# A change to a kernel

A Trainium2 kernel in raw Bass. Each change is traced through the code before it is run; then its result is given, and at the end why.

## The inputs

From the reference program:

~~~python
D_MODEL = 1024
BATCH = 1
SEQ = 2048
DEPTH = 1
DEC_BATCH = 1
DEC_SEQ = 64
PAST_LEN = 128
CHUNK = 64
MIX_WIDTH = D_MODEL
ATTN_WIDTH = MIX_WIDTH // 2
POOL_WIDTH = MIX_WIDTH - ATTN_WIDTH
HEAD_DIM = 64
N_HEADS = ATTN_WIDTH // HEAD_DIM
POOL_WINDOWS = (2, 4, 8, 16)
N_POOL_GROUPS = len(POOL_WINDOWS)
POOL_GROUP = POOL_WIDTH // N_POOL_GROUPS
POOL_HIST = max(POOL_WINDOWS) - 1
Q_BLOCK = 128
EPS = 1e-6
IN_COLS = 4 * ATTN_WIDTH + N_HEADS + 2 * POOL_WIDTH
kernel_name = "fox_pool_hybrid_stream_step"
_drawn_inputs = setup_inputs
def setup_inputs(seed: int = 0) -> dict:
    key = jax.random.key(seed)
    ks = jax.random.split(key, 20)
    f32 = jnp.float32
    D = D_MODEL
    nrm = lambda k, s: jax.random.normal(k, s, f32)
    return {
        "x_prompt": nrm(ks[0], (BATCH, SEQ, D)),
        "x_sample": nrm(ks[1], (DEC_BATCH, DEC_SEQ, D)),
        "c_prompt": nrm(ks[2], (BATCH, D)),
        "c_sample": nrm(ks[3], (DEC_BATCH, D)),
        "cache_k": nrm(ks[4], (DEPTH, DEC_BATCH, PAST_LEN, N_HEADS, HEAD_DIM)),
        "cache_v": nrm(ks[5], (DEPTH, DEC_BATCH, PAST_LEN, N_HEADS, HEAD_DIM)),
        "cache_logf": jax.nn.log_sigmoid(nrm(ks[6], (DEPTH, DEC_BATCH, PAST_LEN, N_HEADS)) + 2.0),
        "state_pool": nrm(ks[7], (DEPTH, DEC_BATCH, POOL_HIST, POOL_WIDTH)),
        "norm_g": 1.0 + 0.05 * nrm(ks[8], (DEPTH, D)),
        "w_ada": 0.3 * D ** -0.5 * nrm(ks[9], (DEPTH, D, 3 * D)),
        "b_ada": 0.02 * nrm(ks[10], (DEPTH, 3 * D)),
        "w_in": D ** -0.5 * nrm(ks[11], (DEPTH, D, IN_COLS)),
        "b_f": 0.1 * nrm(ks[12], (DEPTH, N_HEADS)),
        "w_pool": POOL_GROUP ** -0.5 * nrm(ks[13], (DEPTH, N_POOL_GROUPS, POOL_GROUP, POOL_GROUP)),
        "pool_scale": 1.0 + 0.1 * nrm(ks[14], (DEPTH, POOL_WIDTH)),
        "w_out": MIX_WIDTH ** -0.5 * nrm(ks[15], (DEPTH, MIX_WIDTH, D)),
        "final_g": 1.0 + 0.05 * nrm(ks[16], (D,)),
    }
def setup_inputs(seed=0):
    import zlib
    import numpy as np
    out = dict(_drawn_inputs(seed))
    spreads = {}
    factors = {'cache_k': 8.0, 'cache_v': 8.0, 'cache_logf': 8.0, 'state_pool': 8.0, 'pool_scale': 7.873}
    for name, (base, spread) in spreads.items():
        noise = np.random.default_rng([zlib.crc32(name.encode()), seed]).standard_normal(out[name].shape)
        drawn = base * np.exp(spread * noise) if base else spread * noise
        out[name] = __import__('jax').numpy.asarray(drawn.astype(out[name].dtype))
    for name, factor in factors.items():
        out[name] = (out[name] * factor).astype(out[name].dtype)
    return out
~~~

## The kernel

This version passes the check below. Parts that the changes do not touch are left out, as marked.

~~~python
from contextlib import ExitStack
import concourse.bass as bass
from concourse import mybir
F32 = mybir.dt.float32
F32R = mybir.dt.float32r
BF16 = mybir.dt.bfloat16
ALU = mybir.AluOpType
ACT = mybir.ActivationFunctionType
AX = mybir.AxisListType.X
P = 128
D = 1024
KT = D // P
SEQ = 2048
DEC = 64
PAST = 128
HEADS = 8
DH = 64
PAIRS = HEADS // 2
GROUPS = 4
WINDOWS = (2, 4, 8, 16)
HIST = 15
A = 512
T = SEQ + DEC
TC = T + PAST
NQ = SEQ // P
EPS = 1e-6
SCALE = 1.0 / 8.0
MASKED = -1e30
CHUNKS = [(0, 512), (512, 512), (1024, 512), (1536, 288), (1824, 288)]
NCH = len(CHUNKS)
COL_Q, COL_K, COL_V, COL_AG, COL_F = 0, A, 2 * A, 3 * A, 4 * A
COL_U = COL_F + HEADS
COL_PG = COL_U + A
ROW_CP, ROW_CS, ROW_G, ROW_B, ROW_PS, NROWS = 0, 8, 16, 24, 48, 52
class Scope(ExitStack):
    def __init__(self, nc, tag):
        super().__init__()
        self.nc, self.tag = nc, tag
    def sb(self, name, shape, dt=F32):
        return self.enter_context(self.nc.sbuf_tensor(f"{self.tag}_{name}", shape, dt))
    def ps(self, name, shape, dt=F32):
        return self.enter_context(self.nc.psum_tensor(f"{self.tag}_{name}", shape, dt))
    def sem(self, name):
        return self.enter_context(self.nc.semaphore(f"{self.tag}_{name}"))
def raw(x):
    return x.bitcast(F32)
class Tile:
    def __init__(self, n, kind, g):
        self.n, self.kind, self.g = n, kind, g
        base = {"K": COL_K, "Q": COL_Q, "U": COL_U, "PG": COL_PG, "AG": COL_AG}[kind]
        self.col = base + g * P
        self.split = kind in ("K", "Q")
class Chunk:
    def __init__(self, i, tile, c):
        self.i, self.tile, self.c = i, tile, c
        self.c0, self.n = CHUNKS[c]
class Use:
    def __init__(self, j, slots):
        self.j, self.slot, self.turn = j, j % slots, j // slots
TILE_ORDER = ([("K", 0), ("Q", 0)] + [(kind, g) for g in range(GROUPS) for kind in ("U", "PG")]
              + [(kind, g) for g in range(1, PAIRS) for kind in ("Q", "K")] + [("AG", g) for g in range(PAIRS)])
TILES = [Tile(n, kind, g) for n, (kind, g) in enumerate(TILE_ORDER)]
TILE_CHUNKS = [Chunk(NCH * t.n + c, t, c) for t in TILES for c in range(NCH)]
NT = NQ + 1
PARTS = [(p * 512, 512) for p in range(4)] + [(SEQ, DEC)]
NP = len(PARTS)
U_DEC = HIST + SEQ
U_ALL = U_DEC + HIST + DEC
ACC_RING, M_RING, F_RING, ROW_RING, HL_RING, D_RING = 5, 3, 2, 2, 2, 2
# ... lines 70 to 96 left out
PROJECT_EVENTS = project_events()
def uses(kinds, slots):
    found = [(kind, x) for kind, x in PROJECT_EVENTS if kinds(kind, x)]
    return {(kind, x.i if isinstance(x, Chunk) else x): Use(j, slots) for j, (kind, x) in enumerate(found)}
def chunk_in(kinds):
    return lambda kind, x: kind == "chunk" and x.tile.kind in kinds
M_USES = uses(lambda kind, x: kind in ("cache", "state", "f_sum", "f_turn", "k_rows", "mix", "tails"), M_RING)
F_EV = {}
# ... lines 105 to 110 left out
F_USES = {key: Use(j, F_RING) for key, j in F_EV.items()}
HL_EV = {}
# ... lines 113 to 119 left out
HL_USES = {key: Use(j, HL_RING) for key, j in HL_EV.items()}
ROW_EV = {}
# ... lines 122 to 124 left out
ROW_USES = {key: Use(j, ROW_RING) for key, j in ROW_EV.items()}
SPLIT_CHUNKS = [ch.i for ch in TILE_CHUNKS if ch.tile.split]
PLAIN_CHUNKS = [ch.i for ch in TILE_CHUNKS if not ch.tile.split]
K_CHUNKS = [ch.i for ch in TILE_CHUNKS if ch.tile.kind == "K"]
def stage_project(nc, io, keep, dram):
    ODD = [1.0 / n for n in (15, 13, 11, 9, 7, 5, 3)]
    NM = NT * HEADS
    VC = A + HEADS
    HALF = A // 2
    V_HALF = ((0, HALF + HEADS), (HALF + HEADS, VC))
    GATE_AT = 3
    with Scope(nc, "prj") as s:
# ... lines 137 to 141 left out
        st = s.sb("st", [P, 6, NT])
# ... lines 143 to 151 left out
        one = s.sb("one", [P, P])
# ... lines 153 to 213 left out
        cols, ident = keep["cols"], keep["ident"]
# ... lines 215 to 221 left out
        pair = sc[:, :].rearrange("p (w k) -> p k w", w=2)
        win = io["w_in"][0].rearrange("(k p) n -> p k n", p=P)
        wada = io["w_ada"][0].rearrange("(k p) n -> p k n", p=P)
        GATE_SLOT = (GATE_AT + 2) % 2
        ITEMS = NT + 1
        block = s.enter_context(nc.Block())
        def rows_of(t):
            return DEC if t == NQ else P
        def token_rows(name, t):
            return io[f"{name}_prompt"][0, 0, t * P:(t + 1) * P] if t < NQ else io[f"{name}_sample"][0, 0]
        def turn_slot(t):
            return t % 2 if t < GATE_AT + 2 else (t + 1) % 2
        def v_slot(t):
            return (t + 1) % 2
        def v_uses(t):
            return (t + 1) // 2
        def split_slots(t, even):
            v = vs[:, v_slot(t), :, :].rearrange("p (a g e) c -> p a g e c", a=2, e=2)
            return (v[:, :, :, 0, 0:DH], v[:, :, :, 1, DH:P]) if even else (v[:, :, :, 0, DH:P], v[:, :, :, 1, 0:DH])
        def heads(x):
            v = x.rearrange("p a (g e d) -> p a g e d", e=2, d=DH)
            return v[:, :, :, 0, :], v[:, :, :, 1, :]
        def v_full_of(t):
            return vf[:, v_slot(t), :].rearrange("p (a c) -> p a c", a=2)
        def u_pieces(c0, n):
            prompt = min(n, max(0, SEQ - c0))
            pieces = [(HIST + c0, 0, prompt)] if prompt else []
            return pieces + ([(U_DEC + HIST + c0 + prompt - SEQ, prompt, n - prompt)] if prompt < n else [])
        def k_blocks(ch):
            end = min(ch.n, SEQ - ch.c0)
            blocks = [(o, min(P, end - o)) for o in range(0, end, P)]
            return blocks + ([(end, ch.n - end)] if end < ch.n else [])
        def k_groups(ch):
            blocks = k_blocks(ch)
            whole = sum(1 for o, n in blocks if n == P)
            return [(0, P, whole)] + [(b, n, 1) for b, (o, n) in enumerate(blocks) if n < P]
        def k_dst(ch, b, n, count):
            off, _ = k_blocks(ch)[b]
            tok, ch_cols = ch.c0 + off, slice(ch.tile.g * 2, ch.tile.g * 2 + 2)
            if tok >= SEQ:
                return io["k_sample"][0, 0, tok - SEQ:tok - SEQ + n, ch_cols, :].rearrange("(b q) h d -> q b (h d)", b=1)
            return io["k_prompt"][0, 0, tok:tok + n * count, ch_cols, :].rearrange("(b q) h d -> q b (h d)", b=count)
        def row_dmas(key):
            kind, x = key
            return {"k_rows": len(k_groups(TILE_CHUNKS[x])) if kind == "k_rows" else 0, "z": 0, "tails": 1}[kind]
        def row_free(key):
            use = ROW_USES[key]
            return 16 * sum(row_dmas(k) for k, v in ROW_USES.items() if v.slot == use.slot and v.j < use.j)
        def row_z(key):
            before = [k for k, v in ROW_USES.items() if v.j == ROW_USES[key].j - ROW_RING and k[0] == "z"]
            return before[0][1][0] * NP + before[0][1][1] + 1 if before else 0
        def of_ags(use):
            return 16 * sum(1 for k, v in F_USES.items() if v.slot == use.slot and v.j < use.j
                            and k not in ("cache", "state") and TILE_CHUNKS[k].tile.kind == "AG")
        def of_before(use):
            return next((k for k, v in F_USES.items() if v.j == use.j - F_RING), None)
        def m_wait(eng, sem, key, ahead):
            eng.wait_ge(sem, M_USES[key].j + ahead)
        def store_v(sp, t):
            n, b = rows_of(t), v_slot(t)
            sp.wait_ge(vf_ok, t + 1)
            sp.dma_start(token_rows("v", t).rearrange("s h d -> s (h d)"), vf[0:n, b, :]).then_inc(v_out[b], 16)
            sp.wait_ge(vlo_ok, t + 2)
            sp.dma_start(dram["v"][t, 0:n, :], raw(vs[0:n, b, :, :]).rearrange("p h c -> p (h c)")).then_inc(vs_out[b], 16)
        def load_weights(sp, n):
            if n >= 1:
                sp.wait_ge(wt_lo, n)
            else:
                sp.wait_ge(xn_ok, NT)
            sp.dma_start(wraw[:, :, :], win[:, :, TILES[n].col:TILES[n].col + P]).then_inc(wt_in, 16)
        def store_chunk(sp, ch):
            t, cs = ch.tile, slice(ch.c0, ch.c0 + ch.n)
            if t.split:
                use = HL_USES[ch.i]
                name = "k" if t.kind == "K" else "q"
                sp.wait_ge(free_d, SPLIT_CHUNKS.index(ch.i) + 1)
                sp.dma_start(dram[name][t.g, 0, :, cs], raw(ohi[use.slot][:, 0:ch.n])).then_inc(hl_out[use.slot], 16)
                sp.dma_start(dram[name][t.g, 1, :, cs], raw(olo[use.slot][:, 0:ch.n])).then_inc(hl_out[use.slot], 16)
            elif t.kind == "AG":
                use = F_USES[ch.i]
                sp.wait_ge(free_a, PLAIN_CHUNKS.index(ch.i) + 1)
                sp.dma_start(dram["ag"][t.g, :, cs], of[use.slot][:, 0:ch.n]).then_inc(of_out[use.slot], 16)
# ... lines 304 to 393 left out
        def _(pool):
            pool.memset(ident[:, :], 0.0).then_inc(const, 1)
            pool.memset(keep["mask"][:, :], 0.0).then_inc(const, 1)
            pool.memset(one[:, :], 1.0).then_inc(const, 1)
            pool.wait_ge(const, 3)
            pool.affine_select(out=ident[:, :], in_=ident[:, :], compare_op=ALU.not_equal, fill=1.0, base=0,
                               pattern=[[-1, P]], channel_multiplier=1).then_inc(const, 1)
            pool.affine_select(out=keep["mask"][:, :], in_=keep["mask"][:, :], compare_op=ALU.is_ge, fill=MASKED,
                               base=0, pattern=[[-1, P]], channel_multiplier=1).then_inc(const, 1)
            pool.affine_select(out=tri[:, :], in_=one[:, :], compare_op=ALU.is_ge, fill=0.0,
                               base=0, pattern=[[1, P]], channel_multiplier=-1).then_inc(const, 1)
            pool.wait_ge(const, 6)
            pool.tensor_copy(keep["identb"][:, :], ident[:, :]).then_inc(const, 1)
            pool.memset(fx[:, :, :], 0.0).then_inc(fill, 1)
            for g, w in enumerate(WINDOWS):
                for t in range(HIST + 1):
                    pool.memset(early[:, g, t:t + 1], w / min(t + 1, w)).then_inc(early_ok, 1)
            for t in range(NT):
                n = rows_of(t)
                pool.wait_ge(hi_ok, t + 1)
                pool.tensor_tensor(hlo[:, :, t * P:t * P + n], hf[:, t % 2, :].rearrange("p (k c) -> p k c", k=KT)[:, :, 0:n],
                                   raw(hhi[:, :, t * P:t * P + n]), ALU.subtract).then_inc(lo_ok, 1)
            for t in TILES:
                pool.wait_ge(wt_hi, t.n + 1)
                pool.tensor_tensor(wlo[t.n % 2][:, :, :], wraw[:, :, :], raw(whi[t.n % 2][:, :, :]),
                                   ALU.subtract).then_inc(wt_lo, 1)
        @block.tensor
        def _(pe):
            def turn(t):
                n, b = rows_of(t), turn_slot(t)
                pe.wait_ge(xn_ok, t + 1)
                if t == GATE_AT + 2:
                    pe.wait_ge(hf_ok, KT * t)
                elif t == GATE_AT + 3:
                    pe.wait_ge(g_ok, 2)
                elif t >= 2:
                    pe.wait_ge(hf_ok, KT * (t - 1))
                for k in range(KT):
                    mm = pe.transpose(xps[b][:, k * P:k * P + n], xn[0:n, t % 2, k * P:(k + 1) * P], ident[0:n, 0:n])
                mm.then_inc(xturn, 1)
            def gate():
                pe.wait_ge(g_in, 64)
                pe.wait_ge(hf_ok, KT * (GATE_AT + 1))
                for n in range(2):
                    for k in range(KT):
                        mm = pe.matmul(xps[GATE_SLOT][0:2, n * 512:(n + 1) * 512], pair[:, k, :], graw[:, k, n * 512:(n + 1) * 512],
                                       start=(k == 0), stop=(k == KT - 1))
                mm.then_inc(g_full, 1)
            def value(t):
                n = rows_of(t)
                pe.wait_ge(lo_ok, t + 1)
                if t >= 2:
                    pe.wait_ge(vlo_ok, t)
# ... lines 447 to 477 left out
            for kind, x in PROJECT_EVENTS:
# ... lines 479 to 512 left out
                elif kind == "f_sum":
                    pe.wait_ge(f_ok, 2)
                    NF = NQ * HEADS
# ... lines 516 to 544 left out
        def _(act):
            def load_x(t):
                if t >= NT:
                    return
                n = rows_of(t)
                if t >= 2:
                    act.wait_ge(xn_ok, t - 1)
                src = io["x_prompt"][0, t * P:(t + 1) * P, :] if t < NQ else io["x_sample"][0]
                act.dma_start(xt[0:n, t % 2, :], src).then_inc(x_in[t % 2], 16)
            def square(t):
                n = rows_of(t)
                act.wait_ge(x_in[t % 2], 16 * (t // 2 + 1))
                if t >= 1:
                    act.wait_ge(sq, t)
                act.activation(junk[0:n, :], xt[0:n, t % 2, :], ACT.Square, accum_out=st[0:n, 0, t:t + 1]).then_inc(sq, 1)
            def root(t):
                n = rows_of(t)
                act.wait_ge(var, 2 * t + 2)
                act.activation(st[0:n, 3, t:t + 1], st[0:n, 2, t:t + 1], ACT.Sqrt).then_inc(rs, 1)
            def norm(t):
                n = rows_of(t)
                if t >= 2:
                    act.wait_ge(xturn, t - 1)
                act.wait_ge(nr, 3 * t + 3)
                act.activation(xn[0:n, t % 2, :], xt[0:n, t % 2, :], ACT.Copy, scale=st[0:n, 5, t:t + 1]).then_inc(xn_ok, 1)
                load_x(t + 2)
            def high(t):
                n = rows_of(t)
                act.wait_ge(hf_ok, KT * (t + 1))
                if t == KT:
                    act.wait_ge(g_out, 16)
                act.activation(hhi[:, :, t * P:t * P + n], hf[:, t % 2, :].rearrange("p (k c) -> p k c", k=KT)[:, :, 0:n],
                               ACT.Copy).then_inc(hi_ok, 1)
            def values(t):
                n, b = rows_of(t), v_slot(t)
                if t >= 0:
                    src = vps[t % 2][0:n, :, 0:HALF]
                    act.wait_ge(v_full, t + 1)
                    if t >= 1:
                        act.wait_ge(v_out[b], 16 * (v_uses(t) - (b == 0)))
                    act.activation(v_full_of(t)[0:n], src, ACT.Copy).then_inc(vf_ok, 1)
                else:
                    act.wait_ge(cv_in, 16)
# ... lines 588 to 593 left out
            def weights(n):
                act.wait_ge(wt_in, 16 * (n + 1))
                if n >= 2:
                    act.wait_ge(full, NCH * (n - 1))
                act.activation(whi[n % 2][:, :, :], wraw[:, :, :], ACT.Copy).then_inc(wt_hi, 1)
            load_x(0)
            load_x(1)
            act.wait_ge(cols_ok, 1)
            act.activation(sc[:, :], cols[:, ROW_CP:ROW_CP + 2 * KT], ACT.Silu).then_inc(silu_ok, 1)
            for t in range(2):
                square(t)
# ... lines 605 to 608 left out
            for k in range(KT):
                if k % 4 == 0:
                    act.wait_ge(vw_in[k // 4], 48)
                act.activation(vhi_w[:, k, :], vraw[:, k, :], ACT.Copy).then_inc(w_hi, 1)
            act.wait_ge(m_full, 1)
            for n in range(2):
                act.activation(mrow[:, n * 512:(n + 1) * 512], ada[n][0:2, :], ACT.Copy).then_inc(m_row, 1)
            norm(2)
            square(3)
# ... lines 618 to 634 left out
            for kind, x in PROJECT_EVENTS:
                if kind == "weights":
                    weights(x)
                elif kind == "chunk":
# ... lines 639 to 649 left out
                    if t.kind == "K":
                        act.activation(of[use.slot][:, 0:x.n], src, ACT.Copy).then_inc(kf_ok, 1)
                    elif t.kind == "AG":
                        act.activation(of[use.slot][:, 0:x.n], src, ACT.Silu).then_inc(free_a, 1)
# ... lines 654 to 665 left out
                    if t.split:
                        use = HL_USES[x.i]
                        if use.turn:
                            act.wait_ge(hl_out[use.slot], 32 * use.turn)
                        act.activation(ohi[use.slot][:, 0:x.n], src, ACT.Copy, scale=SCALE if t.kind == "Q" else 1.0).then_inc(split_hi, 1)
                elif kind == "cache":
                    use = HL_USES["cache"]
                    m_wait(act, m_done, ("cache", 0), 1)
                    if use.turn:
                        act.wait_ge(hl_out[use.slot], 32 * use.turn)
                    act.activation(ohi[use.slot][:, :], mps[M_USES["cache", 0].slot][:, :], ACT.Copy).then_inc(z_hi, 1)
                elif kind == "f_turn":
                    m_wait(act, m_done, ("f_turn", 0), 1)
                    act.wait_ge(v_out[0], 16 * (NT // 2))
                    bank = mps[M_USES["f_turn", 0].slot]
                    act.activation(fhi[:, 0, :], bank[:, 0:P], ACT.Copy).then_inc(f_hi, 1)
                    act.activation(fhi[0:2 * HEADS, 1, :], bank[0:2 * HEADS, P:2 * P], ACT.Copy).then_inc(f_hi, 1)
                elif kind == "z":
                    use, w = HL_USES[x], PARTS[x[1]][1]
                    m_wait(act, m_free, ("mix", x), 1)
                    act.wait_ge(hl_out[use.slot], 32 * use.turn)
                    act.activation(ohi[use.slot][:, 0:w], row[ROW_USES["z", x].slot][:, 0:w], ACT.Copy).then_inc(z_hi, 1)
        @block.vector
        def _(dve):
            def stats(t):
                n = rows_of(t)
                r = [st[0:n, i, t:t + 1] for i in range(6)]
                dve.wait_ge(sq, t + 1)
                dve.tensor_scalar(r[1], r[0], 1.0 / D, EPS, ALU.mult, ALU.add).then_inc(var, 1)
                dve.wait_ge(var, 2 * t + 1)
                dve.reciprocal(r[2], r[1]).then_inc(var, 1)
                dve.wait_ge(rs, t + 1)
                dve.tensor_scalar(r[4], r[3], r[3], r[1], ALU.mult, ALU.mult).then_inc(nr, 1)
                dve.wait_ge(nr, 3 * t + 1)
                dve.tensor_scalar(r[5], r[4], -0.5, 1.5, ALU.mult, ALU.add).then_inc(nr, 1)
                dve.wait_ge(nr, 3 * t + 2)
                dve.tensor_scalar(r[5], r[5], r[3], None, ALU.mult).then_inc(nr, 1)
            def modulate(t):
                n = rows_of(t)
                which = 0 if t < NQ else 1
                dve.wait_ge(xturn, t + 1)
                if t >= 2:
                    dve.wait_ge(lo_ok, t - 1)
                src = xps[turn_slot(t)]
                for k in range(KT):
                    dve.tensor_scalar(hf[:, t % 2, k * P:k * P + n], src[:, k * P:k * P + n],
                                      keep["scale"][:, k, which:which + 1], keep["shift"][:, k, which:which + 1],
                                      ALU.mult, ALU.add).then_inc(hf_ok, 1)
            def lows(t):
                n = rows_of(t)
                src = vps[t % 2][0:n, :, 0:HALF] if t >= 0 else v_full_of(t)
                dve.wait_ge(vhi_ok, t + 2)
                if t >= 0:
                    last = dve.tensor_tensor(fx[0:n, :, t], vps[t % 2][0:n, 0, HALF:HALF + HEADS], bfb[0:n, :], ALU.add)
                if t == NT - 1:
                    last.then_inc(f_step, 1)
                for d, x, hi in zip(split_slots(t, False), heads(src), split_slots(t, True)):
                    last = dve.tensor_tensor(d[0:n], x, raw(hi[0:n]), ALU.subtract)
                last.then_inc(vlo_ok, 1)
# ... lines 725 to 727 left out
                def step(ins):
                    d_count[0] += 1
                    ins.then_inc(d_step, 1)
                    dve.wait_ge(d_step, d_count[0])
# ... lines 732 to 761 left out
            dve.wait_ge(turned, 1)
            dve.tensor_copy(cols[:, :], ada[0][:, 0:NROWS]).then_inc(cols_ok, 1)
            dve.wait_ge(cols_ok, 1)
            dve.tensor_scalar(one_b[:, :], cols[:, ROW_B + KT:ROW_B + 2 * KT], 1.0, None, ALU.add).then_inc(ab, 1)
            stats(0)
            stats(1)
# ... lines 768 to 778 left out
            dve.tensor_tensor(keep["shift"][:, :, :], cps[:, 0], cols[:, ROW_B:ROW_B + KT].unsqueeze(2).broadcast_to(wide),
                              ALU.add).then_inc(ab, 1)
            dve.tensor_tensor(keep["scale"][:, :, :], cps[:, 1], one_b[:, :].unsqueeze(2).broadcast_to(wide), ALU.add).then_inc(ab, 1)
            dve.wait_ge(ab, 3)
            dve.tensor_tensor(keep["scale"][:, :, :], keep["scale"][:, :, :],
                              cols[:, ROW_G:ROW_G + KT].unsqueeze(2).broadcast_to(wide), ALU.mult).then_inc(ab, 1)
            dve.wait_ge(ab, 4)
            modulate(0)
# ... lines 787 to 791 left out
            for t in range(NT):
                if t == GATE_AT:
                    dve.wait_ge(g_full, 1)
                    dve.wait_ge(gb_in, 16)
                    for n in range(2):
                        cs = slice(n * 512, (n + 1) * 512)
                        dve.tensor_tensor(grow[:, cs], xps[GATE_SLOT][0:2, cs], gate_b[:, cs], ALU.add).then_inc(g_ok, 1)
                if t + 4 < NT:
                    stats(t + 4)
# ... lines 801 to 806 left out
            def step(ins):
                nonlocal count
                count += 1
                ins.then_inc(f_step, 1)
                dve.wait_ge(f_step, count)
# ... lines 812 to 905 left out
    def __init__(self, index, head, c):
        self.index, self.head, self.c = index, head, c
        self.pair, self.e = divmod(head, 2)
        self.blocks, self.pieces, self.units, self.outs = [], [], [], []
class Block:
    def __init__(self, step, row, m, q0, w0, k0, n, b, mask0, last):
        self.step, self.row, self.m, self.q0 = step, row, m, q0
        self.w0, self.k0, self.n, self.b = w0, k0, n, b
        self.mask0, self.last = mask0, last
class Piece:
    def __init__(self, step, row, m, part, w0, n):
        self.step, self.row, self.m, self.part, self.w0, self.n = step, row, m, part, w0, n
class Unit:
    def __init__(self, step, out, tile, w0, keys, q0, width, skip):
        self.step, self.out, self.tile, self.w0, self.keys = step, out, tile, w0, keys
        self.q0, self.width, self.skip, self.n = q0, width, skip, width - skip
        self.dec = tile >= NQ
        self.first = self.last = False
class Out:
    def __init__(self, step, q0, width):
        self.step, self.q0, self.width, self.cols = step, q0, width, slice(q0, q0 + width)
NR = NQ + 1
PIECE = 1024
ORDER = (3, 2, 1, 0)
STEPS = [Step(4 * h + n, h, c) for h in range(HEADS) for n, c in enumerate(ORDER)]
BLOCKS, PIECES, UNITS, OUTS = [], [], [], []
def put(table, own, item):
    item.i = len(table)
    table.append(item)
    own.append(item)
    return item
# ... lines 937 to 959 left out
S_RING, T_RING, W_RING, O_RING = 3, 3, 4, 2
LAG = 3
def front_share(st, done, want):
    ev = []
    for blk in st.blocks[done:want]:
        ev.append(("score", blk))
        if blk.last:
            ev.append(("row_max", blk))
    return ev
def exps_of(st, row):
    return [("exp", p) for p in st.pieces if p.row == row]
def attention_events():
# ... lines 972 to 974 left out
    def values(upto):
        nonlocal vals
        out = []
        while vals < upto:
            u = UNITS[vals]
            out.append(("value", u))
            if u.last:
                out.append(("out", u.out))
            vals += 1
        return out
    def front(st, done, want):
        nonlocal late
        share = front_share(st, done, want)
        ev.extend(late)
        late = []
        for kind, blk in share:
            ev.append((kind, blk))
            if kind == "row_max":
                late += exps_of(st, blk.row)
    first = STEPS[0]
    for done in range(len(first.blocks)):
# ... lines 996 to 999 left out
    for i, st in enumerate(STEPS):
        nxt = STEPS[i + 1] if i + 1 < len(STEPS) else None
        done, total = 0, len(nxt.blocks) if nxt else 0
# ... lines 1003 to 1018 left out
EVENTS = attention_events()
def stage_attend(nc, io, keep, dram):
    KQ = DH + 4
    NB, NU, NO = len(BLOCKS), len(UNITS), len(OUTS)
    with Scope(nc, "att") as s:
# ... lines 1024 to 1026 left out
        kb = [s.sb(f"kb{e}", [KQ, TC], F32R) for e in range(2)]
        vt = [s.sb(f"vt{e}", [P, NQ + 2, P], F32R) for e in range(2)]
        wx = s.sb("wx", [P, 4, 2048])
        wy = s.sb("wy", [P, 4, 1536])
        whi = [s.sb(f"whi{n}", [P, 512], F32R) for n in range(W_RING)]
        wlo = [s.sb(f"wlo{n}", [P, 512], F32R) for n in range(W_RING)]
        top = s.sb("top", [P, 2, NR, 4])
        nm = s.sb("nm", [P, 2, NR])
        den = s.sb("den", [P, 2, NR, 2])
        rec = s.sb("rec", [P, 2, NR])
        tmp = s.sb("tmp", [P, 2, 512])
        att = s.sb("att", [P, T])
        rb = s.sb("rb", [P, T])
        ag = s.sb("ag", [P, T])
        zhi = [s.sb(f"zhi{n}", [P, 512], F32R) for n in range(2)]
        zlo = [s.sb(f"zlo{n}", [P, 512], F32R) for n in range(2)]
        sps = [s.ps(f"sps{n}", [P, 512]) for n in range(S_RING)]
        tps = [s.ps(f"tps{n}", [P, 512]) for n in range(T_RING)]
        ops = [s.ps(f"ops{n}", [P, 512]) for n in range(O_RING)]
        qk_in = [s.sem(f"qk_in{e}") for e in range(2)]
        v_in = [s.sem(f"v_in{e}") for e in range(2)]
        names = ("s_full", "s_free", "row_ok", "exp_ok", "t_full", "hi_ok", "lo_ok", "val_ok", "low_out", "out_ok",
                 "den_sum", "rec_ok", "ag_in", "g_mul", "g_hi", "g_z", "g_lo")
        (s_full, s_free, row_ok, exp_ok, t_full, hi_ok, lo_ok, val_ok, low_out, out_ok,
         den_sum, rec_ok, ag_in, g_mul, g_hi, g_z, g_lo) = (s.sem(n) for n in names)
        rd_out, rb_in, z_out = ([s.sem(f"{n}{e}") for e in range(2)] for n in ("rd_out", "rb_in", "z_out"))
        QK, V = 16 * 10, 16 * 3
        NS = len(ORDER) + 1
        block = s.enter_context(nc.Block())
        def halves(e):
            return (slice(0, DH), slice(DH, P)) if e == 0 else (slice(DH, P), slice(0, DH))
        def weights(st, row):
            if row == NQ:
                return wy[0:DEC, 0, 512:512 + DEC + PAST]
            return (wx if st.c % 2 else wy)[:, row % 4, :]
        def rows_done(st):
            return sum(sum(b.last for b in x.blocks) for x in STEPS[:st.index + 1])
        def gates(out):
            return NS * out.step.pair + out.i % NS
        def load_qk(sp, h):
            pair, e = divmod(h, 2)
            lo, hi = e * DH, (e + 1) * DH
            q, k = dram["q"], dram["k"]
            for dst, src in ((qa[e][0:DH, :], q[pair, 0, lo:hi, :]), (qa[e][DH:P, :], q[pair, 1, lo:hi, :]),
                             (ka[e][0:DH, :], k[pair, 0, lo:hi, :]), (ka[e][DH:P, :], k[pair, 0, lo:hi, :]),
                             (qb[e][0:DH, :], q[pair, 0, lo:hi, :]), (kb[e][0:DH, :], k[pair, 1, lo:hi, :]),
                             (qb[e][DH:KQ, 0:SEQ], dram["fqp"][:, h, :]), (qb[e][DH:KQ, SEQ:T], dram["fqd"][:, h, :]),
                             (kb[e][DH:KQ, 0:SEQ], dram["fkp"][:, h, :]), (kb[e][DH:KQ, SEQ:TC], dram["fkd"][:, h, :])):
                sp.dma_start(raw(dst), src).then_inc(qk_in[e], 16)
        def load_v(sp, h):
            e = h % 2
            v = dram["v"][:, :, bass.ts(h, P)]
            sp.dma_start(raw(vt[e][0:DEC, :, :]), v[:, 0:DEC].rearrange("t p c -> p t c")).then_inc(v_in[e], 16)
            for a, b in ((0, NQ), (NQ + 1, NQ + 2)):
                sp.dma_start(raw(vt[e][DEC:P, a:b, :]), v[a:b, DEC:P].rearrange("t p c -> p t c")).then_inc(v_in[e], 16)
        def recs(st):
            return 16 * (sum(len(x.outs) for x in STEPS[:st.index + 1] if x.e == st.e))
        def rec_out(sp, st):
            sp.wait_ge(rec_ok, st.index + 1)
            c, h, e = st.c, st.head, st.e
            sp.dma_start(dram["rden"][h, 512 * c:512 * c + 512].rearrange("(t p) -> p t", p=P),
                         rec[:, e, 4 * c:4 * c + 4], allow_slow_non_contiguous=True).then_inc(rd_out[e], 16)
            if c == 0:
                sp.dma_start(dram["rden"][h, SEQ:T].rearrange("(p t) -> p t", t=1), rec[0:DEC, e, NQ:NR]).then_inc(rd_out[e], 16)
        def gate_in(sp, st):
            sp.wait_ge(rd_out[0], 16 * NS * (st.pair + 1))
            sp.wait_ge(rd_out[1], recs(st))
            for out in st.outs:
                n = gates(out)
                if st.pair >= 1:
                    sp.wait_ge(g_lo, n - NS + 1)
                if n >= 2:
                    sp.wait_ge(g_mul, n - 1)
                for e in range(2):
                    sp.dma_start(rb[halves(e)[0], out.cols],
                                 dram["rden"][2 * st.pair + e, out.cols].partition_broadcast(DH)).then_inc(rb_in[n % 2], 16)
        def gate_out(sp, st):
            for out in st.outs:
                sp.wait_ge(g_lo, gates(out) + 1)
                for part, z in enumerate((zhi, zlo)):
                    sp.dma_start(dram["z"][part, st.pair, :, out.cols], raw(z[gates(out) % 2][:, 0:out.width])).then_inc(z_out[gates(out) % 2], 16)
        @block.sync
        def _(sp):
            load_qk(sp, 0)
            load_v(sp, 0)
            sp.dma_start(ag[:, :], dram["ag"][0]).then_inc(ag_in, 16)
            load_qk(sp, 1)
            load_v(sp, 1)
            for st in STEPS:
                rec_out(sp, st)
                if st.e == 1:
                    gate_in(sp, st)
                prev = STEPS[st.index - 1] if st.index else None
                if st.c == 3 and 1 <= st.head < HEADS - 1:
                    before = STEPS[st.index - 1]
                    sp.wait_ge(s_full, before.blocks[-1].i + 1)
                    load_qk(sp, st.head + 1)
                    sp.wait_ge(val_ok, before.units[-1].i + 1)
                    load_v(sp, st.head + 1)
                if prev and prev.e == 1:
                    gate_out(sp, prev)
                    if prev.c == 0:
                        sp.dma_start(ag[:, :], dram["ag"][prev.pair + 1]).then_inc(ag_in, 16)
            gate_out(sp, STEPS[-1])
            for n in range(2):
                sp.wait_ge(z_out[n], 32 * (NS * PAIRS // 2))
        @block.tensor
        def _(pe):
            for kind, x in EVENTS:
                st = x.step if kind != "den" else x
                h, e = st.head, st.e
                if kind == "score":
                    if x is STEPS[4 * h].blocks[0]:
                        pe.wait_ge(qk_in[e], QK * (h // 2 + 1))
                    if x.i >= S_RING:
                        pe.wait_ge(s_free, x.i - S_RING + 1)
                    bank = sps[x.i % S_RING]
                    q, k = slice(x.q0, x.q0 + x.m), slice(x.k0, x.k0 + x.n)
                    pe.matmul(bank[0:x.m, 0:x.n], qa[e][:, q], ka[e][:, k], start=True, stop=False)
                    mm = pe.matmul(bank[0:x.m, 0:x.n], qb[e][:, q], kb[e][:, k], start=False, stop=not x.last)
                    if x.last:
                        mm = pe.matmul(bank[0:x.m, x.mask0:x.mask0 + x.m], keep["identb"][0:x.m, 0:x.m],
                                       keep["mask"][0:x.m, 0:x.m], start=False, stop=True)
                    mm.then_inc(s_full, 1)
                elif kind == "turn":
                    need = max(p.i for p in st.pieces if (p.row == NQ) == x.dec and p.w0 <= x.w0)
                    pe.wait_ge(exp_ok, need + 1)
                    if x.i >= T_RING:
                        pe.wait_ge(lo_ok, x.i - T_RING + 1)
                    bank = tps[x.i % T_RING]
                    if x.dec:
                        mm = pe.transpose(bank[0:x.keys, 0:DEC], weights(st, NQ)[:, x.w0:x.w0 + x.keys], keep["ident"][0:DEC, 0:DEC])
                    else:
                        for t in range(x.skip // P, 4):
                            mm = pe.transpose(bank[:, t * P:(t + 1) * P], weights(st, 4 * st.c + t)[:, x.w0:x.w0 + P],
                                              keep["ident"][:, :])
                    mm.then_inc(t_full, 1)
                elif kind == "value":
                    if x is STEPS[4 * h].units[0]:
                        pe.wait_ge(v_in[e], V * (h // 2 + 1))
                    if x.first and x.out.i >= O_RING:
                        pe.wait_ge(out_ok, x.out.i - O_RING + 1)
                    pe.wait_ge(lo_ok, x.i + 1)
                    bank = ops[x.out.i % O_RING]
                    b = x.i % W_RING
                    for part in (whi, wlo):
                        mm = pe.matmul(bank[:, x.skip:x.width], vt[e][0:x.keys, x.tile, :],
                                       part[b][0:x.keys, x.skip:x.width],
                                       start=(x.first and part is whi), stop=(x.last and part is wlo))
                    mm.then_inc(val_ok, 1)
        @block.scalar
        def _(act):
            for kind, x in EVENTS:
                st = x.step if kind != "den" else x
                e = st.e
                if kind == "exp":
                    act.wait_ge(row_ok, rows_done(st) - sum(b.last for b in st.blocks) + 1
                                + [b.row for b in st.blocks if b.last].index(x.row))
                    if x.i == st.pieces[0].i and st.index >= 8:
                        act.wait_ge(rec_ok, st.index - 8 + 1)
                    w = weights(st, x.row)[0:x.m, x.w0:x.w0 + x.n]
                    act.activation(w, w, ACT.Exp, bias=nm[0:x.m, e, x.row:x.row + 1],
                                   accum_out=den[0:x.m, e, x.row, x.part:x.part + 1]).then_inc(exp_ok, 1)
                elif kind == "turn":
                    act.wait_ge(t_full, x.i + 1)
                    if x.i >= W_RING:
                        act.wait_ge(val_ok, x.i - W_RING + 1)
                    act.activation(whi[x.i % W_RING][0:x.keys, x.skip:x.width], tps[x.i % T_RING][0:x.keys, x.skip:x.width],
                                   ACT.Copy).then_inc(hi_ok, 1)
                elif kind == "out":
                    b = x.i % O_RING
                    main, low = halves(e)
                    act.wait_ge(val_ok, st.units[-1].i + 1 if x is st.outs[-1] else st.units[-3].i + 1)
                    if x.i >= O_RING:
                        act.wait_ge(out_ok, x.i - O_RING + 1)
                    act.activation(tmp[main, b, 0:x.width], ops[b][low, 0:x.width], ACT.Copy).then_inc(low_out, 1)
        @block.vector
        def _(dve):
            rows = 0
            for kind, x in EVENTS:
                st = x.step if kind != "den" else x
                e = st.e
                if kind == "score":
                    dve.wait_ge(s_full, x.i + 1)
                    if x is st.blocks[0] and st.index >= 2:
                        dve.wait_ge(t_full, STEPS[st.index - 2].units[-1].i + 1)
                    dve.tensor_scalar(weights(st, x.row)[0:x.m, x.w0:x.w0 + x.n], sps[x.i % S_RING][0:x.m, 0:x.n],
                                      1.0, None, ALU.mult, ALU.max,
                                      accum_out=top[0:x.m, e, x.row, x.b:x.b + 1]).then_inc(s_free, 1)
                elif kind == "row_max":
                    dve.wait_ge(s_free, x.i + 1)
                    dve.tensor_reduce(nm[0:x.m, e, x.row:x.row + 1], top[0:x.m, e, x.row, 0:x.b + 1], AX, ALU.max,
                                      negate=True).then_inc(row_ok, 1)
                elif kind == "low":
                    b = x.i % W_RING
                    dve.wait_ge(hi_ok, x.i + 1)
                    dve.tensor_tensor(wlo[b][0:x.keys, x.skip:x.width], tps[x.i % T_RING][0:x.keys, x.skip:x.width],
                                      raw(whi[b][0:x.keys, x.skip:x.width]), ALU.subtract).then_inc(lo_ok, 1)
                elif kind == "out":
                    b = x.i % O_RING
                    main, _ = halves(e)
                    dve.wait_ge(low_out, x.i + 1)
                    if st.pair >= 1:
                        dve.wait_ge(g_lo, gates(x) - NS + 1)
                    dve.tensor_tensor(att[main, x.cols], ops[b][main, 0:x.width], tmp[main, b, 0:x.width],
                                      ALU.add).then_inc(out_ok, 1)
                elif kind == "den":
                    r = slice(4 * x.c, 4 * x.c + 4)
                    dve.wait_ge(exp_ok, x.pieces[-1].i + 1)
                    if x.c == 3 and x.head >= 2:
                        dve.wait_ge(rd_out[e], 16 * NS * (x.head // 2))
                    if x.c >= 2:
                        dve.tensor_tensor(den[:, e, r, 0], den[:, e, r, 0], den[:, e, r, 1], ALU.add).then_inc(den_sum, 1)
                        dve.wait_ge(den_sum, 2 * x.head + ORDER.index(x.c) + 1)
                    if x.c == 0:
                        dve.reciprocal(rec[0:DEC, e, NQ:NR], den[0:DEC, e, NQ:NR, 0])
                    dve.reciprocal(rec[:, e, r], den[:, e, r, 0]).then_inc(rec_ok, 1)
        @block.gpsimd
        def _(pool):
            for out in OUTS:
                if out.step.e == 0:
                    continue
                pair, cols = out.step.pair, out.cols
                n = gates(out)
                hi, lo = zhi[n % 2][:, 0:out.width], zlo[n % 2][:, 0:out.width]
                pool.wait_ge(ag_in, 16 * (pair + 1))
                pool.wait_ge(rb_in[n % 2], 32 * (n // 2 + 1))
                pool.tensor_tensor(ag[:, cols], ag[:, cols], rb[:, cols], ALU.mult).then_inc(g_mul, 1)
                pool.wait_ge(out_ok, out.i + 1)
                pool.wait_ge(g_mul, n + 1)
                if n >= 2:
                    pool.wait_ge(z_out[n % 2], 32 * (n // 2))
                pool.tensor_tensor(hi, ag[:, cols], att[:, cols], ALU.mult).then_inc(g_hi, 1)
                pool.tensor_tensor(rb[:, cols], ag[:, cols], att[:, cols], ALU.mult).then_inc(g_z, 1)
                pool.wait_ge(g_hi, n + 1)
                pool.wait_ge(g_z, n + 1)
                pool.tensor_tensor(lo, rb[:, cols], raw(hi), ALU.subtract).then_inc(g_lo, 1)
def stage_out(nc, io, keep, dram):
    NT = NQ + 1
    with Scope(nc, "fin") as s:
        wraw = s.sb("wraw", [P, KT, D])
        whi = s.sb("whi", [P, KT, D], F32R)
        wlo = s.sb("wlo", [P, KT, D], F32R)
        zh = [s.sb(f"zh{n}", [P, KT, P], F32R) for n in range(2)]
        zl = [s.sb(f"zl{n}", [P, KT, P], F32R) for n in range(2)]
        x = s.sb("x", [P, 2, D])
        y = s.sb("y", [P, 2, D])
        o = s.sb("o", [P, 2, D])
        gate = s.sb("gate", [P, 2, D])
        fg = s.sb("fg", [P, D])
        st = s.sb("st", [P, 6, NT])
        acc = [s.ps(f"acc{n}", [P, D]) for n in range(2)]
        w_in = [s.sem(f"w_in{n}") for n in range(2)]
        w_hi, w_lo, g_in = (s.sem(n) for n in ("w_hi", "w_lo", "g_in"))
        z_in = [s.sem(f"z_in{n}") for n in range(2)]
        x_in = [s.sem(f"x_in{n}") for n in range(2)]
# ... lines 1283 to 1286 left out
        W = [P] * NQ + [DEC]
        def store(act, t):
            n = W[t]
            act.wait_ge(o_ok, t + 1)
            dst = io["y_prompt"][0, t * P:t * P + n, :] if t < NQ else io["y_sample"][0]
            act.dma_start(dst, o[0:n, t % 2, :]).then_inc(y_out[t % 2], 16)
        @block.sync
        def _(sp):
            for t, n in enumerate(W):
                b = t % 2
                if t >= 2:
                    sp.wait_ge(full, t - 1)
                c0 = t * P
                sp.dma_start(raw(zh[b][:, :, 0:n]), dram["z"][0, :, :, c0:c0 + n].rearrange("k p c -> p k c")).then_inc(z_in[b], 16)
                sp.dma_start(raw(zl[b][:, :, 0:n]), dram["z"][1, :, :, c0:c0 + n].rearrange("k p c -> p k c")).then_inc(z_in[b], 16)
                if t >= 2:
                    sp.wait_ge(yr, 2 * (t - 1))
                sp.dma_start(x[0:n, b, :], io["x_prompt"][0, c0:c0 + n, :] if t < NQ else io["x_sample"][0]).then_inc(x_in[b], 16)
        @block.gpsimd
        def _(pool):
            for which in range(2):
                pool.dma_start(gate[:, which, :], dram["gate"][which].partition_broadcast(P)).then_inc(g_in, 16)
            pool.dma_start(fg[:, :], io["final_g"].partition_broadcast(P)).then_inc(g_in, 16)
        @block.tensor
        def _(pe):
            for t, n in enumerate(W):
                b = t % 2
                pe.wait_ge(z_in[b], 32 * (t // 2 + 1))
                if t >= 2:
                    pe.wait_ge(yg, 2 * (t - 1))
                for k in range(KT):
                    if t == 0:
                        pe.wait_ge(w_lo, k + 1)
                    for m in range(2):
                        cols = slice(m * 512, (m + 1) * 512)
                        out = acc[b][0:n, cols]
                        pe.matmul(out, zh[b][:, k, 0:n], whi[:, k, cols], start=(k == 0), stop=False)
                        pe.matmul(out, zh[b][:, k, 0:n], wlo[:, k, cols], start=False, stop=False)
                        mm = pe.matmul(out, zl[b][:, k, 0:n], whi[:, k, cols], start=False, stop=(k == KT - 1))
                mm.then_inc(full, 1)
        @block.scalar
        def _(act):
            half = KT // 2
            for n in range(2):
                k = slice(n * half, (n + 1) * half)
                act.dma_start(wraw[:, k, :], wv[:, k, :]).then_inc(w_in[n], 16)
            for k in range(KT):
                if k % half == 0:
                    act.wait_ge(w_in[k // half], 16)
                act.activation(whi[:, k, :], wraw[:, k, :], ACT.Copy).then_inc(w_hi, 1)
            for t, n in enumerate(W):
                b = t % 2
                act.wait_ge(yr, 2 * (t + 1))
                if t >= 2:
                    act.wait_ge(y_out[b], 16 * (t // 2))
                act.activation(o[0:n, b, :], y[0:n, b, :], ACT.Square, accum_out=st[0:n, 0, t:t + 1]).then_inc(sq, 1)
                act.wait_ge(var, 2 * t + 2)
                act.activation(st[0:n, 3, t:t + 1], st[0:n, 2, t:t + 1], ACT.Sqrt).then_inc(rs, 1)
                if t >= 1:
                    store(act, t - 1)
            store(act, NT - 1)
            for n in range(2):
                act.wait_ge(y_out[n], 16 * len(W[n::2]))
        @block.vector
        def _(dve):
            for k in range(KT):
                dve.wait_ge(w_hi, k + 1)
                dve.tensor_tensor(wlo[:, k, :], wraw[:, k, :], raw(whi[:, k, :]), ALU.subtract).then_inc(w_lo, 1)
            def finish(t):
                n = W[t]
                r = [st[0:n, i, t:t + 1] for i in range(6)]
                dve.wait_ge(sq, t + 1)
                dve.tensor_scalar(r[1], r[0], 1.0 / D, EPS, ALU.mult, ALU.add).then_inc(var, 1)
                dve.wait_ge(var, 2 * t + 1)
                dve.reciprocal(r[2], r[1]).then_inc(var, 1)
                dve.wait_ge(rs, t + 1)
                dve.tensor_scalar(r[4], r[3], r[3], r[1], ALU.mult, ALU.mult).then_inc(nr, 1)
                dve.wait_ge(nr, 3 * t + 1)
                dve.tensor_scalar(r[5], r[4], -0.5, 1.5, ALU.mult, ALU.add).then_inc(nr, 1)
                dve.wait_ge(nr, 3 * t + 2)
                dve.tensor_scalar(r[4], r[5], r[3], None, ALU.mult).then_inc(nr, 1)
                dve.wait_ge(nr, 3 * t + 3)
                dve.scalar_tensor_tensor(out=o[0:n, t % 2, :], in0=y[0:n, t % 2, :], scalar=r[4], in1=fg[0:n, :],
                                         op0=ALU.mult, op1=ALU.mult).then_inc(o_ok, 1)
            dve.wait_ge(g_in, 48)
            for t, n in enumerate(W):
                b = t % 2
                which = 0 if t < NQ else 1
                dve.wait_ge(full, t + 1)
                if t >= 2:
                    dve.wait_ge(o_ok, t - 1)
                for m in range(2):
                    cols = slice(m * 512, (m + 1) * 512)
                    dve.tensor_tensor(y[0:n, b, cols], acc[b][0:n, cols], gate[0:n, which, cols], ALU.mult).then_inc(yg, 1)
                dve.wait_ge(x_in[b], 16 * (t // 2 + 1))
                for m in range(2):
                    cols = slice(m * 512, (m + 1) * 512)
                    dve.wait_ge(yg, 2 * t + m + 1)
                    dve.tensor_tensor(y[0:n, b, cols], y[0:n, b, cols], x[0:n, b, cols], ALU.add).then_inc(yr, 1)
                if t >= 1:
                    finish(t - 1)
            finish(NT - 1)
_IN = ["x_prompt", "x_sample", "c_prompt", "c_sample", "cache_k", "cache_v", "cache_logf", "state_pool",
       "norm_g", "w_ada", "b_ada", "w_in", "b_f", "w_pool", "pool_scale", "w_out", "final_g"]
_OUT = [("y_prompt", (1, SEQ, D)), ("y_sample", (1, DEC, D)),
# ... lines 1392 to 1395 left out
_SCRATCH = {"v": [NQ + 2, P, HEADS * P], "k": [PAIRS, 2, P, TC], "q": [PAIRS, 2, P, T], "ag": [PAIRS, P, T],
            "fqp": [4, HEADS, SEQ], "fqd": [4, HEADS, DEC], "fkp": [4, HEADS, SEQ], "fkd": [4, HEADS, DEC + PAST],
            "gate": [2, D], "z": [2, KT, P, T], "rden": [HEADS, T]}
def build(nc, io):
    dram = {n: nc.dram_tensor(f"scratch_{n}", s, F32, kind="Internal").ap() for n, s in _SCRATCH.items()}
    with Scope(nc, "keep") as s:
        keep = {
            "ident": s.sb("ident", [P, P]), "identb": s.sb("identb", [P, P], BF16), "mask": s.sb("mask", [P, P], BF16),
            "cols": s.sb("cols", [P, NROWS]),
            "shift": s.sb("shift", [P, KT, 2]), "scale": s.sb("scale", [P, KT, 2]),
        }
        stage_project(nc, io, keep, dram)
        stage_attend(nc, io, keep, dram)
        stage_out(nc, io, keep, dram)
def kernel(**inputs):
# ... lines 1411 to 1415 left out
    for name in _IN:
        a = np.ascontiguousarray(inputs[name])
        arrays[f"in_{name}"] = a
        io[name] = nc.dram_tensor(f"in_{name}", a.shape, mybir.dt.from_np(a.dtype), kind="ExternalInput").ap()
    for name, shape in _OUT:
        io[name] = nc.dram_tensor(f"out_{name}", shape, F32, kind="ExternalOutput").ap()
# ... lines 1422 to 1425 left out
~~~

## The check

Each version is built for the chip and then run in the instruction-level simulator with its race detector on. The run must end, and the outputs must be finite and agree with the reference within bounds. A version can fail by a data race, a semaphore race, a deadlock, NaN or inf, wrong values, a read of memory that it has not written, or a refusal by the build. The simulator fills memory that was never written with NaN and refuses most reads of bytes that still belong to an earlier tile. The race detector takes semaphore waits and drains, with what follows from them, as order. Queue order serves between TensorE's matmuls and transposes, except in the row-tile case below; on another engine it does not order a compute instruction's write after an earlier compute instruction's read, whatever the distance. It also counts as data races, when nothing orders them, two engines on one PSUM bank and 32-partition quadrant, reads included; two matmuls from different row tiles of one tiling mode into one bank and quadrant; and two Pool instructions in which different Q7 cores both read or both write the same 16 partitions, the cores being counted from each operand's start partition. A wait on an engine's compute instruction covers its earlier compute instructions. Most reads of SBUF or PSUM bytes last written under another tensor's name are refused, padding included.

## Change 1, to the kernel above

~~~diff
--- before.py
+++ after.py
@@ -1045,10 +1045,11 @@
         ops = [s.ps(f"ops{n}", [P, 512]) for n in range(O_RING)]
         qk_in = [s.sem(f"qk_in{e}") for e in range(2)]
         v_in = [s.sem(f"v_in{e}") for e in range(2)]
-        names = ("s_full", "s_free", "row_ok", "exp_ok", "t_full", "hi_ok", "lo_ok", "val_ok", "low_out", "out_ok",
+        names = ("s_full", "s_free", "row_ok", "exp_ok", "t_full", "hi_ok", "lo_ok", "val_ok", "copied", "out_ok",
                  "den_sum", "rec_ok", "ag_in", "g_mul", "g_hi", "g_z", "g_lo")
-        (s_full, s_free, row_ok, exp_ok, t_full, hi_ok, lo_ok, val_ok, low_out, out_ok,
+        (s_full, s_free, row_ok, exp_ok, t_full, hi_ok, lo_ok, val_ok, copied, out_ok,
          den_sum, rec_ok, ag_in, g_mul, g_hi, g_z, g_lo) = (s.sem(n) for n in names)
+        low_in = [s.sem(f"low_in{n}") for n in range(O_RING)]
         rd_out, rb_in, z_out = ([s.sem(f"{n}{e}") for e in range(2)] for n in ("rd_out", "rb_in", "z_out"))
         QK, V = 16 * 10, 16 * 3
         NS = len(ORDER) + 1
@@ -1165,7 +1166,7 @@
                     if x is STEPS[4 * h].units[0]:
                         pe.wait_ge(v_in[e], V * (h // 2 + 1))
                     if x.first and x.out.i >= O_RING:
-                        pe.wait_ge(out_ok, x.out.i - O_RING + 1)
+                        pe.wait_ge(copied, x.out.i - O_RING + 1)
                     pe.wait_ge(lo_ok, x.i + 1)
                     bank = ops[x.out.i % O_RING]
                     b = x.i % W_RING
@@ -1199,7 +1200,11 @@
                     act.wait_ge(val_ok, st.units[-1].i + 1 if x is st.outs[-1] else st.units[-3].i + 1)
                     if x.i >= O_RING:
                         act.wait_ge(out_ok, x.i - O_RING + 1)
-                    act.activation(tmp[main, b, 0:x.width], ops[b][low, 0:x.width], ACT.Copy).then_inc(low_out, 1)
+                    act.activation(tmp[:, b, 0:x.width], ops[b][:, 0:x.width], ACT.Copy).then_inc(copied, 1)
+                    if st.pair >= 1:
+                        act.wait_ge(g_lo, gates(x) - NS + 1)
+                    act.wait_ge(copied, x.i + 1)
+                    act.dma_start(att[main, x.cols], tmp[low, b, 0:x.width]).then_inc(low_in[b], 16)
         @block.vector
         def _(dve):
             rows = 0
@@ -1222,14 +1227,6 @@
                     dve.wait_ge(hi_ok, x.i + 1)
                     dve.tensor_tensor(wlo[b][0:x.keys, x.skip:x.width], tps[x.i % T_RING][0:x.keys, x.skip:x.width],
                                       raw(whi[b][0:x.keys, x.skip:x.width]), ALU.subtract).then_inc(lo_ok, 1)
-                elif kind == "out":
-                    b = x.i % O_RING
-                    main, _ = halves(e)
-                    dve.wait_ge(low_out, x.i + 1)
-                    if st.pair >= 1:
-                        dve.wait_ge(g_lo, gates(x) - NS + 1)
-                    dve.tensor_tensor(att[main, x.cols], ops[b][main, 0:x.width], tmp[main, b, 0:x.width],
-                                      ALU.add).then_inc(out_ok, 1)
                 elif kind == "den":
                     r = slice(4 * x.c, 4 * x.c + 4)
                     dve.wait_ge(exp_ok, x.pieces[-1].i + 1)
@@ -1244,6 +1241,13 @@
         @block.gpsimd
         def _(pool):
             for out in OUTS:
+                b, (main, _) = out.i % O_RING, halves(out.step.e)
+                done = NS * out.step.pair + (gates(out) % NS if out.step.e else 0)
+                if done:
+                    pool.wait_ge(g_lo, done)
+                pool.wait_ge(low_in[b], 16 * (out.i // O_RING + 1))
+                pool.tensor_tensor(att[main, out.cols], att[main, out.cols], tmp[main, b, 0:out.width], ALU.add).then_inc(out_ok, 1)
+                pool.wait_ge(out_ok, out.i + 1)
                 if out.step.e == 0:
                     continue
                 pair, cols = out.step.pair, out.cols
@@ -1252,7 +1256,6 @@
                 pool.wait_ge(ag_in, 16 * (pair + 1))
                 pool.wait_ge(rb_in[n % 2], 32 * (n // 2 + 1))
                 pool.tensor_tensor(ag[:, cols], ag[:, cols], rb[:, cols], ALU.mult).then_inc(g_mul, 1)
-                pool.wait_ge(out_ok, out.i + 1)
                 pool.wait_ge(g_mul, n + 1)
                 if n >= 2:
                     pool.wait_ge(z_out[n % 2], 32 * (n // 2))
~~~

### Trace

1. The diff, hunk by hunk.
- Hunk 1: semaphore `low_out` is renamed `copied`; `low_in[0..1]` are new.
- Hunk 2: TensorE's reuse of bank `ops[b]` waits on `copied` instead of `out_ok`.
- Hunk 3: ScalarE copies all 128 partitions of `ops[b]` into `tmp[:, b]`, waits on `g_lo` and `copied`, then issues an SBUF-to-SBUF DMA `tmp[low, b]` to `att[main, cols]`, adding 16 to `low_in[b]`.
- Hunk 4: the VectorE "out" branch goes, with its waits on `low_out` and `g_lo` and its `out_ok` increment.
- Hunk 5: GpSimd waits on `g_lo` and `low_in[b]`, adds `tmp[main, b]` into `att[main, cols]`, increments `out_ok` and waits on it.
- Hunk 6: the later `pool.wait_ge(out_ok, out.i + 1)` goes.

2. Numbering. The building of `OUTS` and most of `attention_events` are left out. `NS` = 5, and the final wait `32 * (NS * PAIRS // 2)` = 320 per slot implies 20 gates, so 5 outs per head and 40 in all. `rec_out` gives c == 0 a second DMA, so head h has outs 5h (c=3), 5h+1, 5h+2, and 5h+3, 5h+4 (both c=0). For an odd head of pair p, `gates(out)` = 5p + out.i % 5.

3. PSUM bank `ops[b]`. Its only reader is now the ScalarE copy, after `act.wait_ge(val_ok, ...)`. Can TensorE overwrite early? Out 2 waits `copied` >= 1 (copy of out 0, bank 0); out 39 waits `copied` >= 38 (out 37, bank 1). One engine increments `copied` by 1 per out. The matmul writes `bank[:, x.skip:x.width]` on all 128 partitions, and both halves were read over `0:x.width` before. Nothing unwritten is read.

4. Legality. The DMA runs SBUF to SBUF, fp32 on both sides, 64 partitions, no cast, from the ACT queue; PSUM is not touched. The GpSimd add has SBUF operands only, all three starting at `main` (partition 0 or 64). No space is added.

5. `tmp[:, b]`. The copy of out i waits `out_ok` >= i − 1, the add of out i − 2. That add read `tmp[main, b]` and had waited on `low_in[b]` for the DMA that read `tmp[low, b]`, so both earlier readers are covered. The DMA reads after `act.wait_ge(copied, x.i + 1)`, and the add follows the DMA.

6. `low_in[b]`. Out 0 waits 16 on slot 0, out 1 waits 16 on slot 1, out 2 waits 32 on slot 0, out 39 waits 16·20 = 320 on slot 1. Could two DMAs fill one count? The DMA of out i+2 is issued after ScalarE's wait `out_ok` >= i + 1, which follows GpSimd's wait on the earlier count. One DMA is in flight per slot.

7. `att[main, cols]`. The DMA for out 10 waits `g_lo` >= 5 + 0 − 5 + 1 = 1, the gate of out 5, same columns; `g_lo` follows waits on `g_hi` and `g_z`, the readers of `att`. The earlier add on those bytes (out 0) is covered by `out_ok` >= 9. Within a pair the two heads write different partition halves. The gate reads `att[:, cols]` after `pool.wait_ge(out_ok, out.i + 1)`, which also covers the even head's add.

8. Neighbours on GpSimd. The Trainium skill, "GPSIMD Engine Reference", warns that consecutive Pool instructions do not order the Q7 cores. With `main` = 64..127 the cores counted from the start partition differ from those of a full-partition instruction. Before the add: `done` for out 5 is 0 (previous add waited on through `out_ok`), for out 6 is 1, for out 10 is 5, for out 15 is 5, for out 39 is 19; each equals the number of gates finished. After the add, `out_ok` is awaited at once. This suspicion closes on those two waits.

9. New dependence of `out_ok`. It used to come from VectorE and never waited on a gate of the same pair. It now sits in GpSimd's queue: for the odd head, the add of out j+1 stands behind the gate of out j. That gate waits on `rb_in`, from `gate_in(sp, st)`, after `rec_out`, which waits `rec_ok` >= st.index + 1, which needs that step's exps on ScalarE. ScalarE blocks at out i on `out_ok` >= i − 1. Is there a cycle?

10. Pair 0. Out 7 (step 6) needs the add of 5, with no gate ahead of it. Out 8 (step 7) needs add 6, gate 5, `rec_ok` >= 5 (step 4). Out 9 needs add 7, gate 6, step 5. Out 10 (step 8) needs add 8, gate 7, step 6. Out 11 (step 9) needs add 9, gate 8, `gate_in` of step 7. Out 12 needs add 10 and `g_lo` >= 5. Every "den" required belongs to a step at least two earlier than the blocked out. Its place in `EVENTS` is in left-out lines; its inputs are that earlier step's exps, which precede that step's turns.

11. The sync queue. Steps 4..7 are head 1. At step 4 (c == 3, head 1) the order is `rec_out`, `gate_in` (out 5), then waits on `s_full` and `val_ok` of step 3. At step 5: `gate_in` (out 6, n = 1), `gate_out(step 4)` waits `g_lo` >= 1, needing add 5 and `ag_in` >= 16, available. At step 6, n = 2 waits `g_mul` >= 1. At step 7, n = 3 waits `g_mul` >= 2 and n = 4 waits `g_mul` >= 3: gate 7 needs add 7, so ScalarE's out 7, which needs only add 5. Gate 8's `rb` DMAs are issued ahead of that wait.

12. `z_out`. Gate 8 (n = 3) waits `z_out[1]` >= 32, from `gate_out(step 5)`, issued in step 6's turn. Gate 9 (n = 4) waits `z_out[0]` >= 64, from `gate_out(step 6)` in step 7's turn, needing `g_lo` >= 3. Both depend on earlier outs only.

13. Pair change. At step 8 (head 2, c == 3): `rec_out` needs `rec_ok` >= 9, then `val_ok` of step 7, then `gate_out(step 7)` waits `g_lo` >= 4 and 5, then `ag` is reloaded. Gates 8 and 9 need ScalarE's outs 8 and 9, which need adds 6 and 7. ScalarE's wait before DMA 10 is `g_lo` >= 1; before DMA 14 it is 5, reached by gate 9. Gate 15 (n = 5) waits `z_out[1]` >= 64 and `ag_in` >= 32, both issued in step 8's turn. The `g_lo` wait, moved from VectorE to ScalarE, names only the previous pair. The last pair has the same counts shifted by 15 gates and 30 outs: out 39 needs add 37 and gate 36. No cycle appears.

14. Removed waits and values. `low_out` ordered `tmp` and the bank, now done by `copied` and `low_in`; the `g_lo` wait moved to the new first writer of `att`. The sum is low half plus main half in fp32, as before. All 40 DMAs are awaited by GpSimd.

15. Weighing. No certain fault was found. The riskiest new access is the DMA write into `att[main, x.cols]` over columns the previous pair's gate read, closed by `act.wait_ge(g_lo, gates(x) - NS + 1)`; next is the half-partition add, fenced by `g_lo` and `out_ok`. The remaining doubt is a deadlock through the left-out event order. The version should pass.

Verdict before the run: it passes the check (chance of passing: 80 in 100).

### Result

The version passed the check. It also gave the right result on a Trainium2 chip.

## Why change 1 passed

A near version failed with a data race:

~~~text
RaceCondition: Serialization hazard (Pool instruction with Q7 core 4 reading SBUF partitions 64-79 then Pool instruction with Q7 core 0 reading SBUF partitions 64-79): the earlier instruction is Pool instruction #124 and engine Pool is only synchronized with Pool instructions through #123 when the current instruction issues; two Q7 cores both reading, or both writing, the same 16 SBUF partitions at the same time can corrupt data and hang the Pool engine (seen on trn2 hardware). Make the Pool engine wait for the earlier instruction's completion before it issues the current one.
Earlier instruction:
[cut]
~~~

From that version to this one:

~~~diff
--- before.py
+++ after.py
@@ -1243,4 +1243,7 @@
             for out in OUTS:
                 b, (main, _) = out.i % O_RING, halves(out.step.e)
+                done = NS * out.step.pair + (gates(out) % NS if out.step.e else 0)
+                if done:
+                    pool.wait_ge(g_lo, done)
                 pool.wait_ge(low_in[b], 16 * (out.i // O_RING + 1))
                 pool.tensor_tensor(att[main, out.cols], att[main, out.cols], tmp[main, b, 0:out.width], ALU.add).then_inc(out_ok, 1)
~~~

The weakest place is the new GpSimd add on `att[main, out.cols]`. For an odd head `halves` gives `main = slice(DH, P)`. Q7 cores are counted from the operand's start partition, so core 0 reads partitions 64-79. The gate instructions start at partition 0, where core 4 reads 64-79. The deciding rule is stated by the check and the message: two Pool instructions in which different cores both read the same 16 partitions need a completion wait between them.

The gate's last instruction, `pool.tensor_tensor(lo, rb[:, cols], raw(hi), ALU.subtract).then_inc(g_lo, 1)`, had no Pool wait on `g_lo` behind it in the earlier kernel. That was safe there, since every Pool instruction of this stage started at partition 0. Now the add of out 6 follows the gate of out 5.

The near version lacks `pool.wait_ge(g_lo, done)`. Its message shows core 4, then core 0, with Pool synchronized through #123 and not #124. The message is cut before it names the instructions, but the code leaves one kind of pair, a gate's subtract and the odd head's next add: only that add has core 0 on partitions 64-79, and the waits on `g_hi` and `g_z` cover everything before the subtract.

`done` is 1 for out 6, 5 for out 10 and 19 for out 39, the number of gates issued so far. In the other direction `pool.wait_ge(out_ok, out.i + 1)` separates the add from the next Pool instruction. The hazard is real on trn2; the near version on a chip is not run.

The trace in hindsight. Step 8 decided it: it named the shifted core count for `main` = 64..127 and closed it on the `g_lo` and `out_ok` waits; its values 0, 1, 5, 5, 19 recount correctly. Step 15 ranked this add second, behind the DMA into `att`; the near version's run shows a race without the `g_lo` wait before the add. Step 2 inferred the numbering of `OUTS` from constants, and step 10 placed the "den" events by a guess about the left-out `attention_events`. The finished run settles that deadlock doubt.

To carry over. When a change adds a GpSimd instruction whose operands start at a different partition from its Pool neighbours, check that a completion wait stands before it and after it, even where the two touch different tensors. Count that wait against the last instruction of the previous loop trip.
